# Two transformer layers: windowed attention, causal convolution, feed-forward and gated embeddings

A Trainium2 kernel in Tile, and a series of changes to it. Each change is traced through the code, then its result is given.

`record` writes the two layers as a list of operations on symbolic values, and `op` derives dependencies between them from the boxes of columns and partitions that they read and write. `schedule` simulates the engines, picks ready operations by section rank from `ORDER`, and gives each pooled value a numbered slot of its kind under `SLOTS` and `RESERVE`. `emit` then walks the resulting list and creates each pooled SBUF value as a Tile tile whose tag is its kind and slot, in pools with `bufs=1`; PSUM values are placed inside four fixed two-bank tiles. Weights and activations are split into a high and a low F32R part, so that three matmul products per block keep close to fp32 precision. Tile orders the engines from the accesses in the emitted list.

## The inputs

The reference program's inputs, by name, type and shape:

~~~text
x_prompt: float32 [1, 512, 1024]
x_sample: float32 [8, 4, 1024]
p_prompt: float32 [2, 1, 512, 256]
p_sample: float32 [2, 8, 4, 256]
cache_k: float32 [2, 8, 128, 2, 64]
cache_v: float32 [2, 8, 128, 2, 64]
state_conv: float32 [2, 8, 30, 512]
g_mix: float32 [2, 1024]
w_in: float32 [2, 1024, 1792]
sinks: float32 [2, 8]
w_dw: float32 [2, 31, 512]
b_dw: float32 [2, 512]
ln_g: float32 [2, 512]
ln_b: float32 [2, 512]
w_pw2: float32 [2, 512, 512]
g_attn_out: float32 [2, 512]
g_conv_out: float32 [2, 512]
w_o: float32 [2, 1024, 1024]
g_ffn: float32 [2, 1024]
w_up: float32 [2, 1024, 4096]
w_down: float32 [2, 4096, 1024]
g_ple: float32 [2, 1024]
w_ple_gate: float32 [2, 1024, 1024]
w_ple: float32 [2, 256, 1024]
g_final: float32 [1024]
~~~

## The kernel

This version passes the check below.

~~~python
import heapq
from contextlib import ExitStack
import numpy as np
import concourse.bass as bass
import concourse.tile as tile
from concourse import mybir
F32 = mybir.dt.float32
F32R = mybir.dt.float32r
AF = mybir.ActivationFunctionType
ALU = mybir.AluOpType
AX = mybir.AxisListType
D = 1024
KD = D // 128
SEQ = 512
NB, NJ = 8, 4
NS = NB * NJ
T = SEQ + NS
HT = T // 2
L = 2
HD = 64
NH = 8
WIN = 128
CK = 31
HIST = CK - 1
DC = 512
EPS = 1e-6
NPAR = 168
US = HIST + SEQ
UW = US + NB * (HIST + NJ)
LD_IN, LD_PLE, LD_OA, LD_PW, LD_OC, LD_FFN, LD_GATE = 0, 14, 16, 20, 22, 26, 90
ORDER = ("st h u0 k v u1 q0 q1 u2 q2 u3 q3 att0 att1 att2 att3 satt an ln ple oa pw cn "
         "conv0 conv1 conv2 conv3 oc ffn gate").split()
SLOTS = {"pair": 21, "hf": 23, "raw": 3, "wh": 3, "wl": 3, "sm": 24, "bank": 8}
COLS = {"pair": 1088, "hf": T, "raw": 1024, "wh": 1024, "wl": 1024, "sm": 8}
RESERVE = {"pair": 3, "hf": 4, "sm": 6, "bank": 2}
KINDS = set(SLOTS) | {"bank2"}
class Val:
    def __init__(self, kind, shape, dt, name):
        self.kind, self.shape, self.dt, self.name = kind, tuple(shape), dt, name
        self.real = None
        self.slot = None
        self.acc = []
        self.users = 0
class Ap:
    def __init__(self, val, chain, p, idx):
        self.val, self.chain, self.p, self.idx = val, chain, p, idx
    def _new(self, step, p=None, idx=None):
        return Ap(self.val, self.chain + (step,), self.p if p is None else p, self.idx if idx is None else idx)
    def __getitem__(self, key):
        if not isinstance(key, tuple):
            key = (key,)
        k0 = key[0]
        p = range(self.p.start, self.p.stop)[k0]
        return self._new(("get", key), p, self.idx[key[1:]])
    def view(self, *dims):
        return self._new(("view", dims), None, self.idx.reshape(dims))
    def perm(self, *order):
        return self._new(("perm", order), None, self.idx.transpose(order))
    def f32(self):
        return self._new(("f32",))
    def unsq(self, axis):
        return self._new(("unsq", axis), None, np.expand_dims(self.idx, axis - 1))
    def bc(self, *shape):
        return self._new(("bc", shape))
    def win(self, n, w):
        return self._new(("win", n, w))
    def box(self):
        ext = max([s[1] + s[2] - 2 for s in self.chain if s[0] == "win"], default=0)
        return self.p.start, self.p.stop, int(self.idx.min()), int(self.idx.max()) + 1 + ext
    def real(self):
        r = self.val.real
        for s in self.chain:
            if s[0] == "get":
                r = r[s[1]]
            elif s[0] == "view":
                n = len(s[1])
                names = "abcdef"[:n]
                r = r.rearrange("p (" + " ".join(names) + ") -> p " + " ".join(names), **dict(zip(names, s[1])))
            elif s[0] == "perm":
                names = "abcdef"[:len(s[1])]
                r = r.rearrange("p " + " ".join(names) + " -> p " + " ".join(names[k] for k in s[1]))
            elif s[0] == "f32":
                r = r.bitcast(F32)
            elif s[0] == "unsq":
                r = r.unsqueeze(s[1])
            elif s[0] == "bc":
                r = r.to_broadcast(list(s[1]))
            elif s[0] == "win":
                d = list(r.ap)
                r = bass.AP(r.tensor, r.offset, d[:-1] + [[1, s[1]], [1, s[2]]])
        return r
def over(a, b):
    return a[0] < b[1] and b[0] < a[1] and a[2] < b[3] and b[2] < a[3]
class Op:
    __slots__ = ("eng", "calls", "dur", "prio", "deps", "outs", "vals", "allocs", "n", "succ", "ready", "end",
                 "start", "func", "lat", "bytes")
class Program:
    def __init__(self):
        self.ops = []
        self.base = 0
        self.seq = 0
        self.n = 0
    def sec(self, name, l=0):
        self.base = (l * len(ORDER) + ORDER.index(name)) * 100000
    def val(self, kind, shape, dt=F32, name="t"):
        self.n += 1
        v = Val(kind, shape, dt, f"{name}{self.n}")
        free = int(np.prod(shape[1:]))
        return Ap(v, (), range(0, shape[0]), np.arange(free).reshape(shape[1:]))
    def op(self, eng, calls, dur, func=None, nbytes=0):
        o = Op()
        o.eng, o.calls, o.dur, o.func, o.bytes = eng, calls, dur, func, nbytes
        o.prio = (self.base, self.seq)
        self.seq += 1
        deps = {}
        vals = {}
        for outs, ins in ((c[2], c[3]) for c in calls):
            for k, a in list(ins.items()) + list(outs.items()):
                if not isinstance(a, Ap):
                    continue
                v = a.val
                vals[id(v)] = v
                w = k in outs
                b = a.box()
                keep = []
                for (bb, ww, oo) in v.acc:
                    if oo is not o and (w or ww) and over(b, bb):
                        deps[id(oo)] = oo
                        if w and b[0] <= bb[0] and b[1] >= bb[1] and b[2] <= bb[2] and b[3] >= bb[3]:
                            continue
                    keep.append((bb, ww, oo))
                v.acc = keep
                if not (keep and keep[-1] == (b, w, o)):
                    v.acc.append((b, w, o))
        o.deps = list(deps.values())
        o.vals = list(vals.values())
        for v in o.vals:
            v.users += 1
        o.allocs = [v for v in o.vals if v.users == 1 and v.kind in KINDS]
        self.ops.append(o)
        return o
    def schedule(self):
        for o in self.ops:
            o.n = len(o.deps)
            o.succ = []
            o.ready = 0.0
        for o in self.ops:
            for d in o.deps:
                d.succ.append(o)
        free = {k: list(range(n)) for k, n in SLOTS.items()}
        left = {id(v): v.users for o in self.ops for v in o.vals}
        want = {k: [] for k in SLOTS}
        for o in self.ops:
            for v in o.allocs:
                heapq.heappush(want["bank" if v.kind == "bank2" else v.kind], (o.prio, id(v), v))
        engs = sorted({o.eng for o in self.ops})
        wait = {e: [] for e in engs}
        heap = {e: [] for e in engs}
        now = {e: 0.0 for e in engs}
        dma = 0.0
        table = None
        events = []
        order = []
        for o in self.ops:
            if o.n == 0:
                heapq.heappush(wait[o.eng], (0.0, o.prio, id(o), o))
        def can(o):
            need = {}
            new = [v for v in o.vals if v.slot is None and v.kind in KINDS]
            for v in new:
                k = "bank" if v.kind == "bank2" else v.kind
                need[k] = need.get(k, 0) + (2 if v.kind == "bank2" else 1)
            for k, n in need.items():
                fr = free[k]
                if len(fr) < n:
                    return False
                w = want[k]
                while w and w[0][2].slot is not None:
                    heapq.heappop(w)
                if w and w[0][0] < o.prio and len(fr) - n < RESERVE.get(k, 0):
                    return False
                if k == "bank" and any(v.kind == "bank2" for v in new):
                    if not any(b % 2 == 0 and b + 1 in fr for b in fr):
                        return False
            return True
        win = 8192 / 2400
        hot, wend, busy = False, win, {}
        t = 0.0
        left_ops = len(self.ops)
        while left_ops:
            while events and events[0][0] <= t:
                _, _, o = heapq.heappop(events)
                for v in o.vals:
                    left[id(v)] -= 1
                    if left[id(v)] == 0 and v.slot is not None:
                        if v.kind == "bank2":
                            free["bank"] += [v.slot, v.slot + 1]
                        else:
                            free[v.kind].append(v.slot)
            progress = False
            for e in engs:
                w, h = wait[e], heap[e]
                while w and w[0][0] <= t:
                    _, p, i, o = heapq.heappop(w)
                    heapq.heappush(h, (p, i, o))
                if now[e] > t or not h:
                    continue
                skipped = []
                pick = None
                while h and len(skipped) < 40:
                    item = heapq.heappop(h)
                    if can(item[2]):
                        pick = item[2]
                        break
                    skipped.append(item)
                for s in skipped:
                    heapq.heappush(h, s)
                if pick is None:
                    continue
                o = pick
                for v in o.vals:
                    if v.slot is not None or v.kind not in KINDS:
                        continue
                    if v.kind == "bank2":
                        fr = free["bank"]
                        b = min(b for b in fr if b % 2 == 0 and b + 1 in fr)
                        fr.remove(b)
                        fr.remove(b + 1)
                        v.slot = b
                    elif v.kind == "bank":
                        fr = free["bank"]
                        lone = [b for b in fr if (b ^ 1) not in fr]
                        b = (lone or fr)[0]
                        fr.remove(b)
                        v.slot = b
                    else:
                        v.slot = free[v.kind].pop(0)
                o.start = t
                dur = o.dur
                if e == "act" and o.func is not None and o.func != table:
                    table = o.func
                    dur += 1.28
                if e == "pe":
                    while wend <= t:
                        b = busy.pop(round(wend / win), 0.0)
                        hot = b > 0.9 * win or (hot and b > 0.05 * win)
                        wend += win
                    if not hot:
                        dur *= 2
                    a, z = t, t + dur
                    while a < z:
                        n = int(a / win + 1e-9) + 1
                        busy[n] = busy.get(n, 0.0) + min(z, n * win) - a
                        a = n * win
                now[e] = t + dur
                o.end = t + dur
                if e == "sp":
                    begin = max(t + 1.3, dma)
                    dma = begin + o.bytes / 360e3 + 0.05
                    o.end = dma + 1.2
                order.append(o)
                left_ops -= 1
                heapq.heappush(events, (o.end, id(o), o))
                for s in o.succ:
                    s.n -= 1
                    s.ready = max(s.ready, o.end + (0.0 if s.eng == e == "pe" else 0.13))
                    if s.n == 0:
                        heapq.heappush(wait[s.eng], (s.ready, s.prio, id(s), s))
                progress = True
            if progress:
                continue
            nxt = [events[0][0]] if events else []
            nxt += [w[0][0] for w in wait.values() if w and w[0][0] > t]
            nxt += [n for e, n in now.items() if n > t and heap[e]]
            if not nxt:
                raise RuntimeError("no operation can start")
            t = min(nxt)
        self.time = max(o.end for o in order)
        return order
class Kernel:
    def __init__(self, i, o):
        self.i, self.o = i, o
        self.pg = Program()
    def sb(self, kind, shape, dt=F32, name="t"):
        return self.pg.val(kind, shape, dt, name)
    def hf(self, cols=T, name="hf"):
        return self.sb("hf", [128, cols], F32, name)
    def fixed(self, shape, name, dt=F32):
        return self.sb("fixed", shape, dt, name)
    def act(self, out, in_, func, scale=1.0, bias=0.0, accum=None):
        n = in_.idx.size
        dur = n / 1200 + (0.052 if in_.val.kind.startswith("bank") else 0.093)
        ins, outs = {"in_": in_}, {"out": out}
        for k, v in (("scale", scale), ("bias", bias)):
            ins[k] = v
            if isinstance(v, Ap):
                dur += 0.093
        if accum is not None:
            outs["accum_out"] = accum
            dur += 0.093
        tab = {AF.Exp: "exp", AF.Sigmoid: "sig"}.get(func)
        self.pg.op("act", [("scalar", "activation", outs, dict(ins, func=func))], dur, tab)
    def tt(self, out, a, b, op, eng="dve"):
        n = out.idx.size
        dur = n / 960 + 0.069 if eng == "dve" else 0.147 + n * 0.00211
        self.pg.op(eng, [({"dve": "vector", "pool": "gpsimd"}[eng], "tensor_tensor", {"out": out},
                          {"in0": a, "in1": b, "op": op})], dur)
    def stt(self, out, a, s, b, op0, op1):
        dur = out.idx.size / 960 + (0.13 if isinstance(s, Ap) else 0.069)
        self.pg.op("dve", [("vector", "scalar_tensor_tensor", {"out": out},
                            {"in0": a, "scalar": s, "in1": b, "op0": op0, "op1": op1})], dur)
    def ts(self, out, a, s1, s2, op0, op1=None):
        ps = a.val.kind.startswith("bank")
        dur = out.idx.size / (960 if ps else 1920) + (0.13 if isinstance(s1, Ap) else 0.069)
        kw = {"in0": a, "scalar1": s1, "scalar2": s2, "op0": op0}
        if op1 is not None:
            kw["op1"] = op1
        self.pg.op("dve", [("vector", "tensor_scalar", {"out": out}, kw)], dur)
    def ttr(self, out, a, b, init, accum):
        self.pg.op("dve", [("vector", "tensor_tensor_reduce", {"out": out, "accum_out": accum},
                            {"in0": a, "in1": b, "scale": 1.0, "scalar": init, "op0": ALU.add, "op1": ALU.max})],
                   out.idx.size / 960 + 0.14)
    def reduce(self, out, a):
        self.pg.op("dve", [("vector", "tensor_reduce", {"out": out}, {"in_": a, "axis": AX.X, "op": ALU.add})],
                   a.idx.size / 960 + 0.069)
    def recip(self, out, a):
        self.pg.op("dve", [("vector", "reciprocal", {"out": out}, {"in_": a})], 0.1)
    def memset(self, a, v):
        self.pg.op("pool", [("gpsimd", "memset", {"ap": a}, {"constant": v})], 0.08 + a.idx.size / 1000)
    def pcopy(self, out, a):
        self.pg.op("pool", [("gpsimd", "tensor_copy", {"out": out}, {"in_": a})], 0.15 + a.idx.size / 600)
    def dma(self, out, in_):
        a = out if isinstance(out, Ap) else in_
        if isinstance(a, Ap):
            n = (a.p.stop - a.p.start) * a.idx.size * 4
        else:
            n = 0
        self.pg.op("sp", [("sync", "dma_start", {"out": out}, {"in_": in_})], 0.5, None, n)
    def mm(self, items):
        calls, dur = [], 0.0
        for out, lhsT, rhs, start, stop in items:
            n = out.idx.size
            if lhsT.val.dt == F32R:
                dur += max(n / 2400 + 0.0025, 0.025)
            else:
                dur += 4 * max(n / 2400 + 0.0005, 0.02)
            calls.append(("tensor", "matmul", {"out": out}, {"lhsT": lhsT, "rhs": rhs, "start": start, "stop": stop,
                                                             "skip_group_check": True}))
        self.pg.op("pe", calls, dur)
    def transpose(self, items):
        calls = [("tensor", "transpose", {"out": o}, {"in_": a, "identity": self.ident}) for o, a in items]
        self.pg.op("pe", calls, 0.108 * len(items))
    def ps2(self):
        return self.sb("bank2", [128, 1024], F32, "ps")
    def ps1(self):
        return self.sb("bank", [128, 512], F32, "pa")
    @staticmethod
    def halves(p):
        return p.view(2, 512)[:, :, 0:HT]
    @staticmethod
    def h2(a):
        return a.view(2, HT)
    def load(self, l, idx):
        raw = self.sb("raw", [128, 1024], F32, "raw")
        self.dma(raw, self.i["wall"][l, idx])
        return raw
    def weights(self, l, idx, m, k, eng="dve"):
        raw = self.load(l, idx)
        wh = self.sb("wh", [128, 1024], F32R, "wh")
        wl = self.sb("wl", [128, 1024], F32R, "wl")
        self.act(wh, raw, AF.Copy)
        self.tt(wl, raw, wh.f32(), ALU.subtract, eng)
        return [(wh.view(m, k, 128)[:, j], wl.view(m, k, 128)[:, j]) for j in range(m)]
    def group(self, w, acts):
        wh, wl = w
        pv = self.halves(self.ps2())
        n = len(acts)
        for k, a in enumerate(acts):
            it = []
            for lh, part in ((wh, 0), (wh, 1), (wl, 0)):
                for h in range(2):
                    it.append((pv[:, h, :], lh[:, k, :], a[:, part, h * HT:(h + 1) * HT],
                               k == 0 and lh is wh and part == 0, k == n - 1 and lh is wl))
            self.mm(it)
        return pv
    def split(self, src, g=None):
        p = self.sb("pair", [128, 2, T], F32R, "pr")
        if g is None:
            self.act(p[:, 0, :], src, AF.Copy)
            self.tt(p[:, 1, :], src, p[:, 0, :].f32(), ALU.subtract)
        else:
            self.act(p[:, 0, :], src, AF.Copy, scale=g)
            self.stt(p[:, 1, :], src, g, p[:, 0, :].f32(), ALU.mult, ALU.subtract)
        return p
    def sqsum(self, tiles, eng="dve"):
        s = None
        for a in tiles:
            q = self.hf()
            self.act(q, a, AF.Square)
            if s is None:
                s = q
            else:
                self.tt(s, s, q, ALU.add, eng)
        return s
    def rstd(self, s, n):
        q = self.ps1()
        it = [(q[:, t:t + 1], s[:, t * 128:(t + 1) * 128], self.ones[:, 0:1], True, True) for t in range(4)]
        it.append((q[:, 4:5], s[:, T - 128:T], self.ones[:, 0:1], True, True))
        self.mm(it)
        rs = self.sb("sm", [128, 8])
        self.ts(rs[:, 0:5], q[:, 0:5], 1.0 / n, EPS, ALU.mult, ALU.add)
        r2 = self.sb("sm", [128, 8])
        self.pg.op("pool", [("gpsimd", "tensor_tensor", {"out": r2[:, 0:5]},
                             {"in0": rs[:, 0:5], "in1": self.mhalf, "op": ALU.pow})], 1.15)
        dg = self.hf()
        self.tt(dg[:, 0:512].view(4, 128), self.ident.unsq(1).bc(128, 4, 128),
                r2[:, 0:4].unsq(2).bc(128, 4, 128), ALU.mult)
        self.ts(dg[:, 512:T], self.ident[:, 96:128], r2[:, 4:5], None, ALU.mult)
        q2 = self.halves(self.ps2())
        self.mm([(q2[:, h, :], self.ones, dg[:, h * HT:(h + 1) * HT], True, True) for h in range(2)])
        r = self.hf()
        self.act(self.h2(r), q2, AF.Copy)
        return r
    def softmax(self, segs, sinks, masks, whole):
        pg = self.pg
        n = len(segs)
        m = self.sb("sm", [128, 8])
        for j, (sv, pv) in enumerate(segs):
            self.ttr(pv, sv, masks[j], sinks[j], m[:, j:j + 1])
        ng = self.sb("sm", [128, 8])
        self.ts(ng[:, 0:n], m[:, 0:n], -1.0, None, ALU.mult)
        rs = self.sb("sm", [128, 8])
        for j, (sv, pv) in enumerate(segs):
            self.act(pv, pv, AF.Exp, bias=ng[:, j:j + 1], accum=rs[:, j:j + 1])
        e = self.sb("sm", [128, 8])
        if whole is not None:
            self.act(e[:, 0:n], ng[:, 0:n], AF.Exp, bias=whole)
        else:
            for j in range(n):
                self.act(e[:, j:j + 1], ng[:, j:j + 1], AF.Exp, bias=sinks[j])
        self.tt(rs[:, 0:n], rs[:, 0:n], e[:, 0:n], ALU.add)
        self.recip(rs[:, 0:n], rs[:, 0:n])
        for j, (sv, pv) in enumerate(segs):
            self.act(pv, pv, AF.Copy, scale=rs[:, j:j + 1])
    def record(self):
        i, o, pg = self.i, self.o, self.pg
        h2 = self.h2
        pg.sec("st")
        par = [self.fixed([128, NPAR], "par") for _ in range(L)]
        self.dma(par[0], i["par"][0])
        x = [self.fixed([128, T], "x") for _ in range(KD)]
        for k in range(KD):
            self.dma(x[k], i["xT"][:, k, :])
        def const(name, shape):
            t = self.fixed(shape, name)
            self.dma(t, i[name])
            return t
        pg.sec("u0")
        ident = self.ident = const("ident", [128, 128])
        cos = const("cos", [128, T])
        sin = const("sin", [128, T])
        self.dma(par[1], i["par"][1])
        maskp = const("maskp", [128, 256])
        masks = const("masks", [128, 160])
        sel = const("sel", [128, 4])
        gfin = const("gfin", [128, KD])
        self.ones = ones = self.fixed([128, 128], "ones")
        self.memset(ones, 1.0)
        self.mhalf = self.fixed([128, 5], "mhalf")
        self.memset(self.mhalf, -0.5)
        sinkp, sinks_ = [], []
        for l in range(L):
            t = self.fixed([128, NH], "sinkp")
            self.dma(t, bass.AP(i["sinks"].tensor, l * NH, [[0, 128], [1, NH]]))
            sinkp.append(t)
            s8 = self.fixed([128, 2, 4], "sel8")
            self.tt(s8, t.view(2, 4), sel.unsq(1).bc(128, 2, 4), ALU.mult)
            t = self.fixed([128, 2], "sinks")
            self.reduce(t, s8)
            sinks_.append(t)
        for l in range(L):
            def sec(name):
                pg.sec(name, l)
            P = par[l]
            g_mix, g_ffn, g_ple = P[:, 0:8], P[:, 8:16], P[:, 16:24]
            g_a, g_c, b_dw, ln_g, ln_b = (P[:, 24 + 4 * n:28 + 4 * n] for n in range(5))
            w_dw = P[:, 44:168].view(4, CK)
            sec("h")
            h = [self.split(x[k], g_mix[:, k:k + 1]) for k in range(KD)]
            R = self.rstd(self.sqsum(x), D)
            sec("u0")
            cosR, sinR = self.hf(), self.hf()
            self.tt(cosR, cos, R, ALU.mult, "pool")
            self.tt(sinR, sin, R, ALU.mult, "pool")
            def in_tile(m):
                return self.group(self.weights(l, LD_IN + m, 1, KD, "dve" if m < 4 else "pool")[0], h)
            U, cT = [], []
            for c in range(4):
                sec(f"u{c}")
                u = self.sb("pair", [128, UW], F32, "U")
                U.append(u)
                us = u[:, US:UW].view(NB, HIST + NJ)
                self.memset(u[:, 0:HIST], 0.0)
                self.dma(us[:, :, 0:HIST], i["stT"][l, c])
                za = in_tile(2 * c)
                zg = in_tile(2 * c + 1)
                t = self.hf()
                self.tt(h2(t), zg, h2(R), ALU.mult)
                self.act(t, t, AF.Sigmoid)
                a = self.hf()
                self.tt(h2(a), za, h2(R), ALU.mult)
                self.tt(u[:, HIST:US], a[:, 0:SEQ], t[:, 0:SEQ], ALU.mult)
                self.tt(us[:, :, HIST:], a[:, SEQ:T].view(NB, NJ), t[:, SEQ:T].view(NB, NJ), ALU.mult)
                self.dma(o["conv_p"][l, c], u[:, SEQ:US])
                self.dma(o["conv_s"][l, c], us[:, :, NJ:])
                sec(f"conv{c}")
                cc = self.hf()
                cT.append(cc)
                ac = self.ps1()
                self.act(ac, u[:, 0:SEQ], AF.Identity, scale=w_dw[:, c, 0:1], bias=b_dw[:, c:c + 1])
                for t in range(1, CK):
                    dst = ac if t < CK - 1 else cc[:, 0:SEQ]
                    self.stt(dst, u[:, t:t + SEQ], w_dw[:, c, t:t + 1], ac, ALU.mult, ALU.add)
                pr = self.sb("pair", [128, NB, NJ, CK], F32, "cs")
                self.tt(pr, us[:, :, 0:CK].win(NJ, CK), w_dw[:, c, :].unsq(1).unsq(1).bc(128, NB, NJ, CK),
                        ALU.mult, "pool")
                self.reduce(cc[:, SEQ:T].view(NB, NJ), pr)
                self.act(cc[:, SEQ:T], cc[:, SEQ:T], AF.Identity, bias=b_dw[:, c:c + 1])
            def rope(m, scale):
                z = in_tile(m)
                zc = self.hf()
                self.act(h2(zc), z, AF.Copy, scale=scale)
                zs = self.hf()
                for b in range(0, 128, 64):
                    self.dma(zs[b:b + 32, :], zc[b + 32:b + 64, :])
                    self.dma(zs[b + 32:b + 64, :], zc[b:b + 32, :])
                self.tt(zc, zc, cosR, ALU.mult)
                self.tt(zs, zs, sinR, ALU.mult)
                self.tt(zc, zc, zs, ALU.add)
                return zc
            sec("k")
            k32 = rope(8, 1.0)
            self.dma(o["kp"][l], k32[:, SEQ - WIN:SEQ])
            self.dma(o["ks_new"][l], k32[:, SEQ:T])
            sec("v")
            z = in_tile(9)
            v32 = self.hf()
            self.tt(h2(v32), z, h2(R), ALU.mult)
            self.dma(o["vp"][l], v32[:, SEQ - WIN:SEQ])
            self.dma(o["vs_new"][l], v32[:, SEQ:T])
            vt, vt2 = self.ps1(), self.ps1()
            self.transpose([(vt[:, b * 128:(b + 1) * 128], v32[:, b * 128:(b + 1) * 128]) for b in range(4)]
                           + [(vt2[0:NS, 0:128], v32[:, SEQ:T])])
            vpad = self.sb("pair", [128, 2, 4, 128], F32, "vpad")
            self.memset(vpad[:, 0, :, 64:128], 0.0)
            self.memset(vpad[:, 1, :, 0:64], 0.0)
            for g in range(2):
                c0 = slice(64 * g, 64 * g + 64)
                self.act(vpad[:, g, :, c0], vt.view(4, 128)[:, :, c0], AF.Copy)
            vn = self.hf(128)
            self.act(vn[0:NS, :], vt2[0:NS, 0:128], AF.Copy)
            qs = self.hf(128)
            qs4 = qs.view(NB, 4, NJ)
            aT = []
            for t in range(4):
                sec(f"q{t}")
                q32 = rope(10 + t, 0.125)
                self.pcopy(qs4[:, :, t, :], q32[:, SEQ:T].view(NB, NJ))
                sec(f"att{t}")
                at = self.hf()
                aT.append(at)
                oo = self.ps1()
                for g in range(2):
                    r = slice(64 * g, 64 * g + 64)
                    Pt = self.sb("pair", [128, 896], F32, "P")
                    segs = []
                    for n in range(4):
                        if n % 2 == 0:
                            S = self.ps1()
                        k0 = max(n * 128 - 128, 0)
                        w = (n + 1) * 128 - k0
                        sv = S[:, (n % 2) * 256:(n % 2) * 256 + w]
                        self.mm([(sv, q32[r, n * 128:(n + 1) * 128], k32[r, k0:k0 + w], True, True)])
                        p0 = max(2 * n - 1, 0) * 128
                        segs.append((sv, Pt[:, p0:p0 + w]))
                    sk = sinkp[l][:, 4 * g + t:4 * g + t + 1]
                    self.softmax(segs, [sk] * 4, [maskp[:, 128:256]] + [maskp] * 3, sk)
                    PT = self.sb("pair", [128, 896], F32, "PT")
                    for bp in range(2):
                        pt = self.ps1()
                        nn = 4 if bp == 0 else 3
                        it = []
                        for d in range(nn):
                            blk, n = bp * 2 + d // 2, bp * 2 + d // 2 + d % 2
                            src = 0 if n == 0 else 2 * n - 1 + (blk - n + 1)
                            it.append((pt[:, d * 128:(d + 1) * 128], Pt[:, src * 128:(src + 1) * 128]))
                        self.transpose(it)
                        self.act(PT[:, bp * 512:bp * 512 + nn * 128], pt[:, 0:nn * 128], AF.Copy)
                    for blk in range(4):
                        w = 128 if blk == 3 else 256
                        self.mm([(oo[:, blk * 128:blk * 128 + w], vpad[:, g, blk, :], PT[:, blk * 256:blk * 256 + w],
                                  g == 0 and blk == 0, g == 1 and blk == 3)])
                self.act(at[:, 0:SEQ], oo, AF.Copy)
            sec("satt")
            self.dma(o["ks_old"][l], i["ckT"][l, :, :, NJ:WIN])
            self.dma(o["vs_old"][l], i["cv"][l, NJ:WIN])
            ck = self.sb("pair", [128, NB, 128], F32, "ck")
            self.dma(ck, i["ckT"][l])
            cv = self.sb("pair", [128, NB, 128], F32, "cvt")
            self.dma(cv, i["cv"][l])
            st = [self.ps1(), self.ps1()]
            it = []
            for b in range(NB):
                cs = slice(b * 16, b * 16 + 16)
                for g in range(2):
                    r = slice(64 * g, 64 * g + 64)
                    it.append((st[g][:, cs], ck[r, b, :], qs[r, cs], True, True))
            self.mm(it)
            sts = self.hf(256).view(2, 128)
            for g in range(2):
                self.act(sts[:, g, :], st[g][:, 0:128], AF.Copy)
            Ps = self.hf(320).view(2, 160)
            segs = []
            for g in range(2):
                r = slice(64 * g, 64 * g + 64)
                S = self.ps1()
                self.transpose([(S[:, 0:128], sts[:, g, :])])
                self.mm([(S[:, 128:160], qs[r, :], k32[r, SEQ:T], True, True)])
                segs.append((S[:, 0:160], Ps[:, g, :]))
            self.softmax(segs, [sinks_[l][:, g:g + 1] for g in range(2)], [masks] * 2, None)
            pt, pt2 = self.ps1(), self.ps1()
            self.transpose([(pt[:, g * 128:(g + 1) * 128], Ps[:, g, 0:128]) for g in range(2)]
                           + [(pt2[0:NS, g * 128:(g + 1) * 128], Ps[:, g, 128:160]) for g in range(2)])
            pc = self.hf(256)
            self.act(pc, pt[:, 0:256], AF.Copy)
            pn = self.hf(256)
            self.act(pn[0:NS, :], pt2[0:NS, 0:256], AF.Copy)
            oo = self.ps1()
            it = [(oo[:, 0:256], vn[0:NS, :], pn[0:NS, :].view(2, NB, 16).perm(1, 0, 2), True, False)]
            for b in range(NB):
                it.append((oo[:, b * 32:(b + 1) * 32], cv[:, b, :], pc.view(2, NB, 16)[:, :, b, :], False, b == NB - 1))
            self.mm(it)
            ov = oo[:, 0:256].view(NB, 2, 4, NJ)
            for g in range(2):
                r = slice(64 * g, 64 * g + 64)
                for t in range(4):
                    self.act(aT[t][r, SEQ:T].view(NB, NJ), ov[r, :, g, t, :], AF.Copy)
            sec("ple")
            pa = []
            for k in range(2):
                raw = self.hf()
                self.dma(raw, i["pT"][l, :, k, :])
                pa.append(self.split(raw))
            pp = []
            for q in range(2):
                for w in self.weights(l, LD_PLE + q, 4, 2, "pool"):
                    pv = self.group(w, pa)
                    t = self.hf()
                    self.act(h2(t), pv, AF.Copy)
                    pp.append(t)
            sec("an")
            Ra = self.rstd(self.sqsum(aT), 512)
            aa = []
            for t in range(4):
                a = self.hf()
                self.stt(a, aT[t], g_a[:, t:t + 1], Ra, ALU.mult, ALU.mult)
                aa.append(self.split(a))
            sec("oa")
            for q in range(4):
                for m, w in enumerate(self.weights(l, LD_OA + q, 2, 4, "pool")):
                    pv = self.group(w, aa)
                    xm = h2(x[2 * q + m])
                    self.tt(xm, pv, xm, ALU.add)
            sec("ln")
            mu = self.halves(self.ps2())
            for c in range(4):
                self.mm([(mu[:, hh, :], ones, cT[c][:, hh * HT:(hh + 1) * HT], c == 0, c == 3) for hh in range(2)])
            for c in range(4):
                self.stt(h2(cT[c]), mu, -1.0 / DC, h2(cT[c]), ALU.mult, ALU.add)
            Rl = self.rstd(self.sqsum(cT), DC)
            sa = []
            for c in range(4):
                t = self.hf()
                self.tt(t, cT[c], Rl, ALU.mult)
                y = self.hf()
                self.act(y, t, AF.Identity, scale=ln_g[:, c:c + 1], bias=ln_b[:, c:c + 1])
                self.act(t, y, AF.Sigmoid)
                self.tt(t, t, y, ALU.mult)
                sa.append(self.split(t))
            sec("pw")
            cn = []
            for q in range(2):
                for w in self.weights(l, LD_PW + q, 2, 4, "pool"):
                    pv = self.group(w, sa)
                    t = self.hf()
                    self.act(h2(t), pv, AF.Copy)
                    cn.append(t)
            sec("cn")
            ca = [self.split(cn[c], g_c[:, c:c + 1]) for c in range(4)]
            Rc = self.rstd(self.sqsum(cn), DC)
            sec("oc")
            for q in range(4):
                for m, w in enumerate(self.weights(l, LD_OC + q, 2, 4, "pool")):
                    pv = self.group(w, ca)
                    t = self.hf()
                    self.tt(h2(t), pv, h2(Rc), ALU.mult)
                    xm = x[2 * q + m]
                    self.tt(xm, t, xm, ALU.add)
            sec("ffn")
            h = [self.split(x[k], g_ffn[:, k:k + 1]) for k in range(KD)]
            R = self.rstd(self.sqsum(x), D)
            for c in range(4):
                hid = []
                for m in range(8):
                    pv = self.group(self.weights(l, LD_FFN + 16 * c + m, 1, KD)[0], h)
                    t = self.hf()
                    self.stt(h2(t), pv, 0.0, h2(R), ALU.max, ALU.mult)
                    self.act(t, t, AF.Square)
                    hid.append(self.split(t))
                for m in range(8):
                    pv = self.group(self.weights(l, LD_FFN + 16 * c + 8 + m, 1, KD)[0], hid)
                    xm = h2(x[m])
                    self.tt(xm, pv, xm, ALU.add)
            sec("gate")
            h = [self.split(x[k], g_ple[:, k:k + 1]) for k in range(KD)]
            R = self.rstd(self.sqsum(x), D)
            for m in range(8):
                pv = self.group(self.weights(l, LD_GATE + m, 1, KD)[0], h)
                t = self.hf()
                self.tt(h2(t), pv, h2(R), ALU.mult)
                self.act(t, t, AF.Sigmoid)
                self.tt(t, t, pp[m], ALU.mult)
                self.tt(x[m], x[m], t, ALU.add)
        R = self.rstd(self.sqsum(x), D)
        for k in range(KD):
            y = self.hf()
            self.stt(y, x[k], gfin[:, k:k + 1], R, ALU.mult, ALU.mult)
            self.dma(o["y"][k], y)
    def emit(self, tc, order):
        nc = tc.nc
        with ExitStack() as ctx:
            fix = ctx.enter_context(tc.tile_pool(name="fix", bufs=1))
            pool = ctx.enter_context(tc.tile_pool(name="slots", bufs=1))
            pp = ctx.enter_context(tc.tile_pool(name="psum", bufs=1, space=bass.MemoryType.PSUM))
            ctx.enter_context(tc.manual_schedule())
            banks = [pp.tile([128, 1024], F32, name=f"psum{b}") for b in range(4)]
            def place(v):
                if v.kind == "fixed":
                    v.real = fix.tile(list(v.shape), v.dt, tag=v.name, name=v.name)
                elif v.kind == "bank2":
                    v.real = banks[v.slot // 2]
                elif v.kind == "bank":
                    v.real = banks[v.slot // 2][:, (v.slot % 2) * 512:(v.slot % 2) * 512 + 512]
                else:
                    free = int(np.prod(v.shape[1:]))
                    t = pool.tile([128, COLS[v.kind]], v.dt, tag=f"{v.kind}{v.slot}", name=v.name)
                    t = t[:, 0:free]
                    if len(v.shape) > 2:
                        names = "abcd"[:len(v.shape) - 1]
                        t = t.rearrange("p (" + " ".join(names) + ") -> p " + " ".join(names),
                                        **dict(zip(names, v.shape[1:])))
                    v.real = t
            def real(a):
                return a.real() if isinstance(a, Ap) else a
            for o in order:
                for v in o.vals:
                    if v.real is None:
                        place(v)
                for eng, method, outs, ins in o.calls:
                    getattr(getattr(nc, eng), method)(**{k: real(a) for k, a in {**outs, **ins}.items()})
                for v in o.vals:
                    v.users -= 1
                    if v.users == 0:
                        v.real = None
def build(tc, i, o):
    k = Kernel(i, o)
    k.record()
    order = k.pg.schedule()
    build.time = k.pg.time
    k.emit(tc, order)
OUTS = {
    "y": (KD, 128, T), "kp": (L, 128, WIN), "vp": (L, 128, WIN), "conv_p": (L, 4, 128, HIST),
    "ks_old": (L, 128, NB, WIN - NJ), "ks_new": (L, 128, NS), "vs_old": (L, WIN - NJ, NB, 128),
    "vs_new": (L, 128, NS), "conv_s": (L, 4, 128, NB, HIST),
}
def feat(a, n):
    return np.ascontiguousarray(a.reshape(n, 128, -1).transpose(1, 0, 2))
def vec(a):
    return a.reshape(-1, 128).T
def prep(inp):
    a = {k: np.asarray(v) for k, v in inp.items()}
    perm = np.array([(g * 4 + t) * HD + d for t in range(4) for g in range(2) for d in range(HD)])
    out = {}
    xall = np.concatenate([a["x_prompt"].reshape(SEQ, D), a["x_sample"].reshape(NS, D)], 0)
    out["xT"] = feat(xall.T, KD)
    out["pT"] = np.stack([feat(np.concatenate([a["p_prompt"][l].reshape(SEQ, -1),
                                               a["p_sample"][l].reshape(NS, -1)], 0).T, 2) for l in range(L)])
    loads = []
    for l in range(L):
        tiles = []
        def cols(w):
            k, m = w.shape[0] // 128, w.shape[1] // 128
            return w.reshape(k, 128, m, 128).transpose(2, 1, 0, 3).reshape(m, 128, k * 128)
        def packed(w, per):
            c = cols(w)
            return c.reshape(-1, per, 128, c.shape[2]).transpose(0, 2, 1, 3).reshape(c.shape[0] // per, 128, -1)
        w = a["w_in"][l]
        wi = cols(np.concatenate([w[:, 0:512][:, perm], w[:, 512:]], 1))
        tiles += [wi[n] for c in range(4) for n in (6 + c, 10 + c)] + [wi[4], wi[5]] + [wi[n] for n in range(4)]
        tiles += list(packed(a["w_ple"][l], 4))
        wo = a["w_o"][l]
        tiles += list(packed(wo[0:512][perm], 2))
        tiles += list(packed(a["w_pw2"][l], 2))
        tiles += list(packed(wo[512:], 2))
        up, dn = cols(a["w_up"][l]), a["w_down"][l]
        for c in range(4):
            tiles += list(up[8 * c:8 * c + 8])
            tiles += list(cols(dn[1024 * c:1024 * (c + 1)]))
        tiles += list(cols(a["w_ple_gate"][l]))
        loads.append(np.stack(tiles))
    out["wall"] = np.stack(loads)
    out["ckT"] = np.ascontiguousarray(a["cache_k"].transpose(0, 3, 4, 1, 2).reshape(L, 128, NB, WIN))
    out["cv"] = np.ascontiguousarray(a["cache_v"].transpose(0, 2, 1, 3, 4).reshape(L, WIN, NB, 128))
    out["stT"] = np.ascontiguousarray(a["state_conv"].transpose(0, 3, 1, 2).reshape(L, 4, 128, NB, HIST))
    out["par"] = np.stack([np.concatenate(
        [vec(a["g_mix"][l]), vec(a["g_ffn"][l]), vec(a["g_ple"][l]), vec(a["g_attn_out"][l][perm]),
         vec(a["g_conv_out"][l]), vec(a["b_dw"][l]), vec(a["ln_g"][l]), vec(a["ln_b"][l]),
         a["w_dw"][l].T.reshape(4, 128, CK).transpose(1, 0, 2).reshape(128, 4 * CK)], 1) for l in range(L)])
    out["sinks"] = np.ascontiguousarray(a["sinks"])
    out["gfin"] = np.ascontiguousarray(vec(a["g_final"]))
    half = HD // 2
    f4 = np.float32
    inv = (f4(1.0) / np.power(f4(10000.0), np.arange(half, dtype=f4) / f4(half))).astype(f4)
    pos = np.concatenate([np.arange(SEQ), np.tile(2048 + np.arange(NJ), NB)]).astype(f4)
    ang = (inv[:, None] * pos[None, :]).astype(f4).astype(np.float64)
    c, s = np.cos(ang).astype(f4), np.sin(ang).astype(f4)
    out["cos"] = np.concatenate([c, c, c, c], 0)
    out["sin"] = np.concatenate([-s, s, -s, s], 0)
    out["ident"] = np.eye(128, dtype=f4)
    q, k = np.arange(128)[:, None], np.arange(128)[None, :]
    out["sel"] = (np.arange(128)[:, None] // 4 % 4 == np.arange(4)[None, :]).astype(f4)
    neg = f4(-1e30)
    out["maskp"] = np.where(np.concatenate([k >= q, k <= q], 1), f4(0), neg).astype(f4)
    b, j = np.arange(128)[:, None] // 16, np.arange(128)[:, None] % 4
    n = np.arange(NS)[None, :]
    out["masks"] = np.where(np.concatenate([k >= j, (n // 4 == b) & (n % 4 <= j)], 1), f4(0), neg).astype(f4)
    return out
def post(r):
    y = r["y"].reshape(D, T)
    def win(w):
        return np.ascontiguousarray(w.transpose(0, 2, 1)).reshape(L, -1, 2, HD)
    kp = win(r["kp"]).reshape(L, 1, WIN, 2, HD)
    vp = win(r["vp"]).reshape(L, 1, WIN, 2, HD)
    kn = win(r["ks_new"]).reshape(L, NB, NJ, 2, HD)
    vn = win(r["vs_new"]).reshape(L, NB, NJ, 2, HD)
    ko = r["ks_old"].transpose(0, 2, 3, 1).reshape(L, NB, WIN - NJ, 2, HD)
    vo = r["vs_old"].transpose(0, 2, 1, 3).reshape(L, NB, WIN - NJ, 2, HD)
    cp = r["conv_p"].reshape(L, DC, HIST).transpose(0, 2, 1).reshape(L, 1, HIST, DC)
    cs = r["conv_s"].reshape(L, DC, NB, HIST).transpose(0, 2, 3, 1)
    c = np.ascontiguousarray
    return (c(y[:, 0:SEQ].T).reshape(1, SEQ, D), c(y[:, SEQ:].T).reshape(NB, NJ, D), kp, vp, c(cp),
            np.concatenate([ko, kn], 2), np.concatenate([vo, vn], 2), c(cs))
def kernel(**inputs):
    import concourse.bacc as bacc
    from concourse.bass_utils import run_bass_kernel_spmd
    arrays = prep(inputs)
    nc = bacc.Bacc("TRN2", target_bir_lowering=False, num_devices=1)
    ins = {k: nc.dram_tensor(k, v.shape, mybir.dt.from_np(v.dtype), kind="ExternalInput").ap() for k, v in arrays.items()}
    outs = {k: nc.dram_tensor("out_" + k, s, F32, kind="ExternalOutput").ap() for k, s in OUTS.items()}
    with tile.TileContext(nc) as tc:
        build(tc, ins, outs)
    r = run_bass_kernel_spmd(nc, [arrays], core_ids=[0]).results[0]
    return post({k: r["out_" + k] for k in OUTS})
~~~

## The check

Each version is built for the chip and then run in the instruction-level simulator with its race detector on. The run must end, and the outputs must be finite and agree with the reference within bounds. A version can fail by a data race (a PSUM bank conflict among them), a semaphore race, a deadlock, NaN or inf, wrong values, a read of memory that it has not written, or a refusal by the build. The simulator fills memory that was never written with NaN and refuses most reads of bytes that still belong to an earlier tile. Tile gives a tile its slot at its first write; tiles of one tag take their slots in the order in which the code first writes them, while other ready work may be reordered; a deadlock over slots is found when the kernel is built.

## Change 1, to the kernel above

~~~diff
--- before.py
+++ after.py
@@ -28,8 +28,8 @@
 US = HIST + SEQ
 UW = US + NB * (HIST + NJ)
 LD_IN, LD_PLE, LD_OA, LD_PW, LD_OC, LD_FFN, LD_GATE = 0, 14, 16, 20, 22, 26, 90
-ORDER = ("st h u0 k v u1 q0 q1 u2 q2 u3 q3 att0 att1 att2 att3 satt an ln ple oa pw cn "
-         "conv0 conv1 conv2 conv3 oc ffn gate").split()
+ORDER = ("st h u0 k v u1 q0 att0 q1 att1 u2 q2 att2 u3 q3 att3 satt ple an "
+         "conv0 conv1 conv2 conv3 ln pw cn oc oa ffn gate").split()
 SLOTS = {"pair": 21, "hf": 23, "raw": 3, "wh": 3, "wl": 3, "sm": 24, "bank": 8}
 COLS = {"pair": 1088, "hf": T, "raw": 1024, "wh": 1024, "wl": 1024, "sm": 8}
 RESERVE = {"pair": 3, "hf": 4, "sm": 6, "bank": 2}
@@ -160,6 +160,7 @@
         dma = 0.0
         table = None
         events = []
+        done = set()
         order = []
         for o in self.ops:
             if o.n == 0:
@@ -183,8 +184,6 @@
                     if not any(b % 2 == 0 and b + 1 in fr for b in fr):
                         return False
             return True
-        win = 8192 / 2400
-        hot, wend, busy = False, win, {}
         t = 0.0
         left_ops = len(self.ops)
         while left_ops:
@@ -240,18 +239,6 @@
                 if e == "act" and o.func is not None and o.func != table:
                     table = o.func
                     dur += 1.28
-                if e == "pe":
-                    while wend <= t:
-                        b = busy.pop(round(wend / win), 0.0)
-                        hot = b > 0.9 * win or (hot and b > 0.05 * win)
-                        wend += win
-                    if not hot:
-                        dur *= 2
-                    a, z = t, t + dur
-                    while a < z:
-                        n = int(a / win + 1e-9) + 1
-                        busy[n] = busy.get(n, 0.0) + min(z, n * win) - a
-                        a = n * win
                 now[e] = t + dur
                 o.end = t + dur
                 if e == "sp":
~~~

The change reorders ORDER, moving each att section next to its q section and oa behind oc, adds an unused set done, and drops the matmul clock model from schedule. Two things are to be checked: whether slots remain for oa to run while oc, now ranked ahead of it, waits for its writes to x, and whether the dependencies recorded in op keep the emitted order right whatever durations schedule assumes.

`self.tt(h2(t), pv, h2(Rc), ALU.mult)` in oc touches no `x`; only `self.tt(xm, t, xm, ALU.add)` waits for oa. The waiting part is at most 8 hf values `t`. With 8 in `pp` and 1 `Rc`, that makes 17 of 23; layer 1's `pT` loads rank behind more than 40 waiting weight loads, where `len(skipped) < 40` ends the search. Each bank pair comes back once its `t` is written, and wh and wl come back after oc's matmuls. oa takes no hf: it reads the `aa` pairs of an, which ranks earlier, and adds from PSUM. For pair, layer 1's `U` and `vpad` make 5, and `aa`, the split values of ln and `ca` make 12: 17 of 21. So oa finds slots while oc waits.

`op` records a dependency, direct or through a covering write, for every overlapping pair with a write, so oc's add on `x` depends on oa's. `schedule` queues an operation only once its `n` is 0, and frees a slot only after its last user's `o.end`. Every dependency and every slot handover therefore points backward in `order`, and no circle can form. Durations only choose among such orders. `done` is never read, and the `pe` block leaves together with its names.

Verdict: it passes the check.

Result: the version passed the check.

## Change 2, on top of change 1

~~~diff
--- before.py
+++ after.py
@@ -160,7 +160,6 @@
         dma = 0.0
         table = None
         events = []
-        done = set()
         order = []
         for o in self.ops:
             if o.n == 0:
@@ -217,9 +216,7 @@
                 if pick is None:
                     continue
                 o = pick
-                for v in o.vals:
-                    if v.slot is not None or v.kind not in KINDS:
-                        continue
+                for v in o.allocs:
                     if v.kind == "bank2":
                         fr = free["bank"]
                         b = min(b for b in fr if b % 2 == 0 and b + 1 in fr)
~~~

The change removes the unused set done and makes the slot-taking loop in schedule run over o.allocs instead of every value of o.vals still without a slot. Two things are to be checked: whether the slots that can counts for an operation are those the loop then takes, and whether the first operation scheduled on each pooled value is the one holding it in o.allocs.

`can` counts every pooled value of `o.vals` whose `slot` is None, while the loop takes slots for `o.allocs` only. An operation that touches an unslotted value first recorded by another operation passes `can` when slots are free, takes nothing, and enters `order` with the value still unowned.

In conv0 to conv3, `cc` is first recorded by the last tap, on `cc[:, 0:SEQ]`. `self.reduce(cc[:, SEQ:T].view(NB, NJ), pr)` writes columns 512 to 544, so `over` finds no overlap and no dependency. It needs one Pool product; the last tap ends a chain of 30. The reduce is picked first, and `cc` gets its slot only at that tap. By then it may be a slot that was still held at the reduce, such as that of `vn`, held until satt's final matmul.

`emit` writes the reduce first, with that tag. It waits for `vn`; the matmul reading `vn` stands later and needs `softmax` results from vector. Vector, which `tc.manual_schedule()` keeps in written order, stands at the reduce. Scalar stops at the bias on `cc[:, SEQ:T]`, its casts stop, and with 3 raw slots oc's fourth load waits for the first's.

Verdict: it deadlocks.

Result: the version deadlocked.

~~~text
DeadlockException: Deadlock detected!
Tile hf103_1584 (needed by I-1585, InstTensorReduce from kernel.py::754) is waiting for a slot of tag 'hf19' of pool 'slots' (bufs=1); all of that tag's slots are held by hf120_529.
Tile raw387_1755 (needed by I-1756, InstDMACopy from kernel.py::754) is waiting for a slot of tag 'raw0' of pool 'slots' (bufs=1); all of that tag's slots are held by raw366_1335.
If the tiles on a line above must be live at the same time, raise bufs= for their tag or give some of them another tag.
  line 854, in kernel: with tile.TileContext(nc) as tc:
~~~

## Change 3, on top of change 1

~~~diff
--- before.py
+++ after.py
@@ -33,7 +33,6 @@
 SLOTS = {"pair": 21, "hf": 23, "raw": 3, "wh": 3, "wl": 3, "sm": 24, "bank": 8}
 COLS = {"pair": 1088, "hf": T, "raw": 1024, "wh": 1024, "wl": 1024, "sm": 8}
 RESERVE = {"pair": 3, "hf": 4, "sm": 6, "bank": 2}
-KINDS = set(SLOTS) | {"bank2"}
 class Val:
     def __init__(self, kind, shape, dt, name):
         self.kind, self.shape, self.dt, self.name = kind, tuple(shape), dt, name
@@ -136,7 +135,7 @@
         o.vals = list(vals.values())
         for v in o.vals:
             v.users += 1
-        o.allocs = [v for v in o.vals if v.users == 1 and v.kind in KINDS]
+        o.allocs = [v for v in o.vals if v.users == 1 and v.kind in SLOTS or v.users == 1 and v.kind == "bank2"]
         self.ops.append(o)
         return o
     def schedule(self):
@@ -152,7 +151,7 @@
         want = {k: [] for k in SLOTS}
         for o in self.ops:
             for v in o.allocs:
-                heapq.heappush(want["bank" if v.kind == "bank2" else v.kind], (o.prio, id(v), v))
+                heapq.heappush(want["bank" if v.kind == "bank2" else v.kind], (o.prio, id(o), o))
         engs = sorted({o.eng for o in self.ops})
         wait = {e: [] for e in engs}
         heap = {e: [] for e in engs}
@@ -167,8 +166,7 @@
                 heapq.heappush(wait[o.eng], (0.0, o.prio, id(o), o))
         def can(o):
             need = {}
-            new = [v for v in o.vals if v.slot is None and v.kind in KINDS]
-            for v in new:
+            for v in o.allocs:
                 k = "bank" if v.kind == "bank2" else v.kind
                 need[k] = need.get(k, 0) + (2 if v.kind == "bank2" else 1)
             for k, n in need.items():
@@ -176,11 +174,11 @@
                 if len(fr) < n:
                     return False
                 w = want[k]
-                while w and w[0][2].slot is not None:
+                while w and id(w[0][2]) in done:
                     heapq.heappop(w)
                 if w and w[0][0] < o.prio and len(fr) - n < RESERVE.get(k, 0):
                     return False
-                if k == "bank" and any(v.kind == "bank2" for v in new):
+                if k == "bank" and any(v.kind == "bank2" for v in o.allocs):
                     if not any(b % 2 == 0 and b + 1 in fr for b in fr):
                         return False
             return True
@@ -217,9 +215,7 @@
                 if pick is None:
                     continue
                 o = pick
-                for v in o.vals:
-                    if v.slot is not None or v.kind not in KINDS:
-                        continue
+                for v in o.allocs:
                     if v.kind == "bank2":
                         fr = free["bank"]
                         b = min(b for b in fr if b % 2 == 0 and b + 1 in fr)
@@ -234,6 +230,7 @@
                         v.slot = b
                     else:
                         v.slot = free[v.kind].pop(0)
+                done.add(id(o))
                 o.start = t
                 dur = o.dur
                 if e == "act" and o.func is not None and o.func != table:
~~~

The change removes KINDS, makes can and the slot-taking loop work from o.allocs, and fills want with operations that are dropped once they are in done. Two things are to be checked: whether the want heap orders its entries and sheds finished ones correctly when one operation allocates several values, and whether each pooled value's first scheduled operation is the one holding it in o.allocs.

A `want` entry is `(o.prio, id(o), o)`. The satt matmul that writes both banks `st` pushes the same operation twice; the entries compare equal and both are popped once `id(o)` is in `done`. The heap holds. But `can` now counts `o.allocs` only, so an operation on a value recorded first elsewhere passes with no slot.

Four `ttr` calls write `Pt` at columns 0, 128, 384 and 640, without overlap or dependency; only `n` = 0 holds `Pt`. `U` (8), `vpad` (2) and `h` (8) leave 3 of 21 pairs. att0's first `P` takes one and its `PT` still heads `want`, so att1's `n` = 0 would leave 1 against 3 and is refused. Its later segments pass.

`PT` then takes the second of the three slots; with three in turn, att1's `P`, the fifth to take one, owns it only afterwards. In `emit`, `P`'s early segment claims that tag first. `PT`'s copy on scalar waits for `P`'s transposes; they need `P`'s exponentials, whose `ng` needs `n` = 0, ordered after the copy. Scalar, which `tc.manual_schedule()` keeps in written order, never reaches them. Vector likewise stops at an early segment of att1's second `P`, on the slot of att0's first `P`.

Verdict: it deadlocks.

Result: the version deadlocked.

~~~text
DeadlockException: Deadlock detected!
Tile raw266_1010 (needed by I-1011, InstDMACopy from kernel.py::754) is waiting for a slot of tag 'raw0' of pool 'slots' (bufs=1); all of that tag's slots are held by raw97_737.
Tile P168_898 (needed by I-900, InstCustomDveAnt from kernel.py::754) is waiting for a slot of tag 'pair18' of pool 'slots' (bufs=1); all of that tag's slots are held by P130_809.
Tile PT137_913 (needed by I-914, InstActivation from kernel.py::754) is waiting for a slot of tag 'pair19' of pool 'slots' (bufs=1); all of that tag's slots are held by P158_882.
If the tiles on a line above must be live at the same time, raise bufs= for their tag or give some of them another tag.
  line 854, in kernel: with tile.TileContext(nc) as tc:
~~~
